# A change to a kernel

A Trainium2 kernel in Tile for eight cores. Each change is traced through the code before it is run; then its result is given, and at the end why.

## The inputs

From the reference program:

~~~python
D_MODEL = 1024
BATCH = 1
SEQ = 256
DEPTH = 2
GRID_W = 64
NA_HEADS = 8
NA_HEAD_DIM = 64
NA_WIDTH = NA_HEADS * NA_HEAD_DIM
NA_KH_MAX = 8
NA_KW = 16
FN_GROUPS = 8
FN_GROUP_DIM = 64
FN_WIDTH = FN_GROUPS * FN_GROUP_DIM
LRU_BLOCKS = 8
LRU_BLOCK_DIM = 64
LRU_WIDTH = LRU_BLOCKS * LRU_BLOCK_DIM
LRU_C = 8.0
CONV_W = 4
CONV_PAD_LEFT = 2
N_BRANCH = 3
BRANCH_WIDTH = 512
SPLITS = [NA_WIDTH, 2 * NA_WIDTH, 3 * NA_WIDTH, 3 * NA_WIDTH + FN_WIDTH,
          3 * NA_WIDTH + FN_WIDTH + LRU_WIDTH, 3 * NA_WIDTH + FN_WIDTH + 2 * LRU_WIDTH]
IN_COLS = 3 * NA_WIDTH + FN_WIDTH + 2 * LRU_WIDTH + N_BRANCH * D_MODEL
D_FF = 3 * D_MODEL
N_EXPERTS = 8
TOP_K = 2
D_FF_EXPERT = D_FF // TOP_K
N_DENSE = (DEPTH + 1) // 2
N_MOE = DEPTH // 2
RMS_EPS = 1e-6
kernel_name = 'hybrid_na_fnet_rglru_moe_encoder'
_drawn_inputs = setup_float32
def setup_float32(seed: int = 0) -> dict:
    key = jax.random.key(0)
    ks = jax.random.split(key, 24)
    f32 = jnp.float32
    def nrm(kk, shape, scale):
        return jax.random.normal(kk, shape, f32) * scale
    a_c = jax.random.uniform(ks[11], (DEPTH, 2, LRU_WIDTH), f32, 0.9, 0.999)
    a_base = a_c ** (1.0 / LRU_C)
    lru_lambda = jnp.log(a_base) - jnp.log1p(-a_base)
    return {
        'x': nrm(ks[0], (BATCH, SEQ, D_MODEL), 1.0),
        'norm_mix_g': 1.0 + nrm(ks[1], (DEPTH, D_MODEL), 0.02),
        'w_in': nrm(ks[2], (DEPTH, D_MODEL, IN_COLS), D_MODEL ** -0.5),
        'b_in': nrm(ks[3], (DEPTH, IN_COLS), 0.02),
        'na_rpb': nrm(ks[4], (DEPTH, NA_HEADS, 2 * NA_KH_MAX - 1, 2 * NA_KW - 1), 0.02),
        'conv_w': nrm(ks[5], (DEPTH, CONV_W, LRU_WIDTH), CONV_W ** -0.5),
        'conv_b': nrm(ks[6], (DEPTH, LRU_WIDTH), 0.02),
        'lru_wa': nrm(ks[7], (DEPTH, 2, LRU_BLOCKS, LRU_BLOCK_DIM, LRU_BLOCK_DIM), LRU_BLOCK_DIM ** -0.5),
        'lru_ba': nrm(ks[8], (DEPTH, 2, LRU_WIDTH), 0.02),
        'lru_wx': nrm(ks[9], (DEPTH, 2, LRU_BLOCKS, LRU_BLOCK_DIM, LRU_BLOCK_DIM), LRU_BLOCK_DIM ** -0.5),
        'lru_bx': nrm(ks[10], (DEPTH, 2, LRU_WIDTH), 0.02),
        'lru_lambda': lru_lambda,
        'w_branch': nrm(ks[12], (DEPTH, N_BRANCH, BRANCH_WIDTH, D_MODEL), BRANCH_WIDTH ** -0.5),
        'w_out': nrm(ks[13], (DEPTH, D_MODEL, D_MODEL), D_MODEL ** -0.5),
        'norm_ffn_g': 1.0 + nrm(ks[14], (DEPTH, D_MODEL), 0.02),
        'ffn_w_gu': nrm(ks[15], (N_DENSE, D_MODEL, 2 * D_FF), D_MODEL ** -0.5),
        'ffn_w_down': nrm(ks[16], (N_DENSE, D_FF, D_MODEL), D_FF ** -0.5),
        'router_w': nrm(ks[17], (N_MOE, D_MODEL, N_EXPERTS), D_MODEL ** -0.5),
        'moe_w_gu': nrm(ks[18], (N_MOE, N_EXPERTS, D_MODEL, 2 * D_FF_EXPERT), D_MODEL ** -0.5),
        'moe_w_down': nrm(ks[19], (N_MOE, N_EXPERTS, D_FF_EXPERT, D_MODEL), D_FF_EXPERT ** -0.5),
        'final_g': 1.0 + nrm(ks[20], (D_MODEL,), 0.02),
    }
def setup_float32(seed=0):
    import zlib
    import numpy as np
    out = dict(_drawn_inputs(seed))
    spreads = {}
    factors = {'na_rpb': 14.599, 'lru_ba': 26.001, 'lru_bx': 7.631, 'final_g': 8.692}
    for name, (base, spread) in spreads.items():
        noise = np.random.default_rng([zlib.crc32(name.encode()), seed]).standard_normal(out[name].shape)
        drawn = base * np.exp(spread * noise) if base else spread * noise
        out[name] = __import__('jax').numpy.asarray(drawn.astype(out[name].dtype))
    for name, factor in factors.items():
        out[name] = (out[name] * factor).astype(out[name].dtype)
    return out
def setup_inputs():
    return {k: jnp.asarray(v).astype(jnp.bfloat16) for k, v in setup_float32(0).items()}
~~~

## The kernel

This version passes the check below. Parts that the changes do not touch are left out, as marked.

~~~python
import contextlib
import numpy as np
import concourse.bass as bass
from concourse import mybir
BF = mybir.dt.bfloat16
F16 = mybir.dt.float16
F32 = mybir.dt.float32
ALU = mybir.AluOpType
AF = mybir.ActivationFunctionType
RG = [list(range(8))]
ALL = ("core_a", "core_b", "hbm")
CAP = 96
def input_shard_spec():
    return {
        "na_rpb": (None, ALL, None, None),
        "conv_w": (None, None, ALL),
        "conv_b": (None, ALL),
        "lru_wa": (None, None, ALL, None, None),
        "lru_wx": (None, None, ALL, None, None),
        "lru_ba": (None, None, ALL),
        "lru_bx": (None, None, ALL),
        "lru_lambda": (None, None, ALL),
# ... lines 23 to 45 left out
def kernel(tc, ins, outs):
    nc = tc.nc
    out = outs[0]
    T = _tables()
    dr = {k: nc.inline_tensor(v, name="tbl_" + k) for k, v in T.items()}
    pid = nc.partition_id()
    with contextlib.ExitStack() as es:
# ... lines 53 to 57 left out
        def W(shape, dt, name, tag=None):
            return wp.tile(shape, dt, name=name, tag=tag or name)
        def S(shape, dt, name, bufs=1, tag=None):
            return ap.tile(shape, dt, name=name, tag=tag or name, bufs=bufs)
        def PS(shape=(128, 512), dt=F32):
            return pp.tile(list(shape), dt, name="bank", tag="bank")
        es.enter_context(tc.manual_schedule(engines={mybir.EngineType.PE, mybir.EngineType.Pool}))
        sy, sc, ve, po, pe = nc.sync, nc.scalar, nc.vector, nc.gpsimd, nc.tensor
        def after(dma, inst):
            tc.add_manual_dep(dma.ins, inst.ins.name,
                              mybir.DependencyInfo(mybir.DependencyClass.Sync, mybir.DependencyReason.DATA))
        one16 = W([128, 128], F16, "one16")
        po.memset(one16[:], 1.0)
        identb = W([128, 128], BF, "identb")
        ident = W([128, 128], F16, "ident")
        def where(out_, in_, pattern, base, mult, op, fill=0.0):
            po.affine_select(out=out_, in_=in_, pattern=pattern, compare_op=op, fill=fill, base=base, channel_multiplier=mult)
        where(identb[:], one16[:], [[-1, 128]], 0, 1, ALU.is_equal)
        where(ident[:], one16[:], [[-1, 128]], 0, 1, ALU.is_equal)
        xt = S([128, 2, 1024], BF, "xt", tag="rcv")
        for h in range(2):
            sy.dma_start(out=xt[:, h], in_=ins["x"][0, h * 128:h * 128 + 128, :])
        gn = W([128, 2, 8], BF, "gn")
        sc.dma_start(out=gn[:], in_=ins["norm_mix_g"].rearrange("l (p s) -> p l s", s=8))
        wa = [W([128, 8, 7, 64], BF, f"wa{l}") for l in range(2)]
        wg = [W([128, 8, 3, 128], BF, f"wg{l}") for l in range(2)]
        wb, wo = {}, {}
        SEG = {"q": 0, "k": 1, "v": 2, "uf": 3, "ux": 4, "ug": 5}
        PLACE = [("ux", 0), ("q", 2), ("uf", 3), ("k", 4), ("ug", 5), ("v", 6)]
        win = [ins["w_in"][l].rearrange("(p s) c -> p s c", s=8) for l in range(2)]
        def load_wa(l, nm):
            pl = dict(PLACE)[nm]
            return sy.dma_start(out=wa[l][:, :, pl, :], in_=win[l][:, :, bass.ds(pid * 64 + SEG[nm] * 512, 64)])
        def load_wg(l, k):
            return sy.dma_start(out=wg[l][:, :, k, :], in_=win[l][:, :, bass.ds(pid * 128 + 3072 + k * 1024, 128)])
        def load_wb(l):
            wb[l] = W([128, 3, 4, 128], BF, f"wb{l}", tag="wb")
            return sy.dma_start(out=wb[l][:], in_=ins["w_branch"][l].rearrange("k (p s) c -> p k s c", s=4))
        def load_wo(l):
            wo[l] = W([128, 8, 128], BF, f"wo{l}", tag="wo")
            return sy.dma_start(out=wo[l][:], in_=ins["w_out"][l].rearrange("(p s) c -> p s c", s=8))
# ... lines 99 to 101 left out
        def load_lrp(j, nm):
            po.dma_start(out=lrp[:, j, :], in_=ins[nm].rearrange("l a d -> (a d) l"))
        load_lrp(0, "lru_lambda")
        for h in range(2):
            po.dma_start(out=cw[h * 64:h * 64 + 64], in_=ins["conv_w"].rearrange("l t d -> d l t"))
        braw = W([128, 2, 2, 64], BF, "braw")
        for j, nm in enumerate(("lru_wa", "lru_wx")):
            po.dma_start(out=braw[:, j], in_=ins[nm].rearrange("l a o c d -> (a o c) l d"))
        for j, nm in ((1, "lru_ba"), (2, "lru_bx")):
            load_lrp(j, nm)
# ... lines 112 to 120 left out
        def load_rb(l):
            return sy.dma_start(out=rb[:, l], in_=bass.AP(rpt, l * 465 + 4 * 31 - 48, [[1, 64], [31, 7], [1, 64]]))
# ... lines 123 to 158 left out
        def mgu_load(m, q, b):
            o = b * 1536 + m * 256
            return lambda: sy.dma_start(out=mgu[:, q * 4:q * 4 + 4, o:o + 256], in_=mgv[:, q * 4:q * 4 + 4, o:o + 256])
# ... lines 162 to 171 left out
        def mdn_load(e, i, n):
            def go():
                if e + i == 0:
                    t = [W([128, 6, 1024], BF, "mdna", tag="fgu"), W([128, 3, 1024], BF, "mdnb", tag="fdn"), W([128, 3, 1024], BF, "mdnc", tag="wg0")]
                    mdn.extend([(t[0], i) for i in range(6)] + [(t[1], i) for i in range(3)] + [(t[2], i) for i in range(3)])
                t, j = mdn[i]
                return sy.dma_start(out=t[:, j:j + n, e * 512:e * 512 + 512], in_=mdv[:, i:i + n, e * 512:e * 512 + 512])
            return go
        late += [mdn_load(e, i, n) for e in range(2) for i, n in ((0, 3), (3, 3), (6, 3), (9, 2), (11, 1))]
        late += [lambda: sy.dma_start(out=fg[:], in_=ins["final_g"][bass.ds(pid * 128, 128)].rearrange("(o c) -> o c", o=1).to_broadcast([128, 128]))]
        def release(n, inst):
            for _ in range(n):
                if late:
                    after(late.pop(0)(), inst)
# ... lines 186 to 190 left out
        ve.tensor_copy(gnf[:], gn[:, 0, :])
        om = S([128, 256], F32, "om")
        ve.memset(om[:, 0:1], 1.0)
        uxp = S([128, 259], F16, "uxp")
        ve.memset(uxp[:], 0.0)
        bd = W([128, 2, 2, 128], BF, "bd")
        ve.memset(bd[:], 0.0)
        def behind(second, first):
            tc.add_manual_dep(second.ins, first.ins.name,
                              mybir.DependencyInfo(mybir.DependencyClass.NoSync, mybir.DependencyReason.DATA))
        turn = [0]
        st = {}
        def entry(*dsts):
            turn[0] += 1
            cm = tc.collective(replica_groups=RG, shared_outs=list(dsts), sems=len(dsts), stream=("even", "odd")[turn[0] % 2])
            return cm, cm.__enter__()
        def bcast(*jobs, entered=None):
            cm, cc = entered or entry(*[j[0] for j in jobs])
            incs = []
            for i, (dst, src, pattern, sizes, form) in enumerate(jobs):
                incs.append(cc.remote_dma_broadcast_einops(dst, src, remote_sem=cc.sems[i], sizes=sizes, **{form: pattern}))
            for i, j in enumerate(jobs):
                cc.wait_inc(cc.sems[i], incs[i], acquire=[j[0]])
            cm.__exit__(None, None, None)
        def r_pow(ms, ims):
            rc = S([128, 2], F32, "rc")
            po.tensor_tensor(rc[:], ms[:], half[:], ALU.pow)
            return ms, rc, ims
        def r_diag(ms, rc, want_rms):
            dr_ = S([128, 2, 128], F16, "dr")
            for h in range(2):
                st["dr"] = ve.tensor_scalar(dr_[:, h, :], ident[:], rc[:, h:h + 1], None, ALU.mult)
            if not want_rms:
                return dr_, None
            rm_ = S([128, 2], F32, "rmsc")
            ve.tensor_tensor(rm_[:], ms[:], rc[:], ALU.mult)
            dm = S([128, 2, 128], F16, "dm")
            for h in range(2):
                st["dm"] = ve.tensor_scalar(dm[:, h, :], ident[:], rm_[:, h:h + 1], None, ALU.mult)
            return dr_, dm
        def r_spread(dr_):
            pr = PS()
            pe.matmul(pr[:, 0:256], one16[:], dr_[:].rearrange("p a b -> p (a b)"), start=True, stop=True)
            r = S([128, 256], F32, "r")
            sc.activation(r[:], pr[:, 0:256], AF.Copy)
            return pr, r
        def scaled(hown, gcol):
            hg = S([128, 256], F32, "hg")
            po.tensor_scalar(hg[:], hown[:], gcol[0], None, ALU.mult)
            return hg
        def residual(pds, hown, hg, gcol, n, mm, busy, meanwhile=None):
            hn = S([128, 256], F32, "hown", bufs=2)
            sso = S([128, 2], F32, "sso")
            xg = S([128, 2, 8, 128], F16, "xg", bufs=2)
            pss = PS()
            jobs = []
            sqs = []
            for t in range(2):
                mm(t)
                tok = slice(t * 128, t * 128 + 128)
                x16 = S([128, 128], F16, f"x16{t}", bufs=2)
                ix = ve.scalar_tensor_tensor(x16[:], pds[t][:, 0:128], gcol[1], hg[:, tok], ALU.mult, ALU.add)
                behind(ve.scalar_tensor_tensor(hn[:, tok], pds[t][:, 0:128], 0.5, hown[:, tok], ALU.mult, ALU.add), ix)
                sq = S([128, 128], BF, f"sqo{t}")
                sc.activation(sq[:], hn[:, tok], AF.Square)
                sqs.append(sq)
                jobs.append((xg[:, t], x16[:], "R (d s) f -> S (R d) s f", {"s": 8}, "repeat"))
            fill(busy, 4)
            fill(x16[:], 2, 128)
            for t in range(2):
                pe.matmul(pss[:, t:t + 1], sqs[t][:], ones[:, 0:1], start=True, stop=True)
            release(n, ve.tensor_scalar(sso[:], pss[:, 0:2], 1.0 / 1024, 1e-6 / 8, ALU.mult, ALU.add))
            ssa = S([128, 8, 2], F32, "ssa")
            jobs.append((ssa[:], sso[:], "R p f -> S p R f", None, "repeat"))
            bcast(*jobs)
            if meanwhile is not None:
                meanwhile()
                fill(x16[:], 2, 128)
            else:
                fill(x16[:], 12, 128)
            ms = S([128, 2], F32, "ms")
            ims = ve.tensor_reduce(ms[:], ssa[:].rearrange("p r h -> p h r"), axis=mybir.AxisListType.X, op=ALU.add)
            return xg, r_pow(ms, ims), hn
        scrap = pw.tile([128, 512], F32, name="scrap")
        def fill(src, n, w=256):
            for _ in range(n):
                pe.matmul(scrap[:, 0:w], ident[0:src.shape[0], :], src, start=True, stop=True)
        def mixer(l, xg, rcs, st, gcol, n0, n1, n2, n3, hook):
            w = wa[l]
            ms, rc, _ = rcs
            def half(ps, c0, t):
                for s in range(8):
                    lh = w[:, s, c0:c0 + 2, :].rearrange("p a b -> p (a b)")
                    i_ = pe.matmul(ps[:, t * 128:t * 128 + 128], lh, xg[:, t, s, :], start=(t == 0 and s == 0), stop=False)
                return i_
            def whole(ps, c0):
                for s in range(8):
                    lh = w[:, s, c0:c0 + 2, :].rearrange("p a b -> p (a b)")
                    i_ = pe.matmul(ps[:, 0:256], lh, xg[:, :, s, :], start=(s == 0), stop=False)
                return i_
            def close(ps, c0):
                lh = brep[:, l, c0:c0 + 2, :].rearrange("p a b -> p (a b)")
                for h in range(2):
                    pe.matmul(ps[:, h * 128:h * 128 + 128], lh, dm[:, h, :], start=False, stop=(h == 1))
            def value(h):
                for s in range(8):
                    pe.matmul(pv[:, h, 0:64], xg[:, h, s, :], w[:, s, 6, :], start=(h == 0 and s == 0), stop=False)
            def close_value():
                for h in range(2):
                    pe.matmul(pv[:, h, 0:64], dm[:, h, :], brep[:, l, 6, :], start=False, stop=(h == 1))
            def conv():
                pc = PS()
                for h, sl, fl in ((0, slice(2, 258), slice(0, 64)), (1, slice(256, 0, -1), slice(64, 128))):
                    ve.tensor_tensor(uxp[fl, sl], p3[fl, 0:256], r[fl], ALU.mult)
                for t in range(4):
                    pe.matmul(pc[:, 0:256], dg[:, l, t, :], uxp[:, t:t + 256], start=(t == 0), stop=(t == 3))
                return pc
            p3 = PS()
            p1 = PS()
            p2 = PS()
            pv = PS((128, 2, 256))
            if l == 0:
                drd, dm = rr0
                prep_bias(0)
                spin(6)
                release(n0, whole(p3, 0))
                pr, r = r_spread(drd)
                spin(3)
                close(p3, 0)
                whole(p1, 2)
                close(p1, 2)
                hook(0)
                pc = conv()
                hook(1)
            else:
                release(n0, half(p3, 0, 0))
                half(p1, 2, 0)
                half(p3, 0, 1)
                half(p1, 2, 1)
                drd, dm = r_diag(ms, rc, True)
                pr, r = r_spread(drd)
                close(p3, 0)
                close(p1, 2)
                whole(p2, 4)
                close(p2, 4)
                pc = conv()
            c = S([128, 256], F16, "c")
            qf = S([128, 256], F16, "qf")
            kg = S([128, 256], F16, "kg")
            prr = PS((128, 2, 256))
            pS = PS((128, 2, 256))
            def gates_in():
                for j in range(2):
                    pe.matmul(prr[:, j, :], bd[:, j, l, :], c[:], start=True, stop=True)
            def scores():
                for qt in range(2):
                    pe.matmul(pS[:, qt, :], qf[0:64, qt * 128:qt * 128 + 128], kg[0:64, :], start=True, stop=True)
            if l == 0:
                ic_ = ve.tensor_scalar(c[:], pc[:, 0:256], cbf[:, l:l + 1], None, ALU.add)
                gates_in()
                whole(p2, 4)
                close(p2, 4)
                behind(ve.tensor_tensor(qf[:], p1[:, 0:256], r[:], ALU.mult), ic_)
                ve.tensor_tensor(kg[:], p2[:, 0:256], r[:], ALU.mult)
                scores()
            else:
                ve.tensor_tensor(qf[:], p1[:, 0:256], r[:], ALU.mult)
                ve.tensor_tensor(kg[:], p2[:, 0:256], r[:], ALU.mult)
                ic_ = ve.tensor_scalar(c[:], pc[:, 0:256], cbf[:, l:l + 1], None, ALU.add)
                scores()
                gates_in()
            value(0)
            value(1)
            close_value()
            yAB = S([128, 4, 2, 256], F16, "yAB")
            yC = S([128, 4, 256], F16, "yC")
            ent = entry(yAB[:], yC[:])
            u = kg[64:128, :]
            u2 = S([128, 256], F32, "u2")
            sc.activation(u2[64:128], u, AF.Square, scale=0.044715 ** 0.5)
            tr = S([128, 256], F32, "tr")
            sc.activation(tr[:], prr[:, 0, :], AF.Tanh, scale=0.5, bias=lbh[:, 1, l:l + 1])
            a = S([128, 256], F32, "a")
            a2 = S([128, 256], F32, "a2")
            def decay():
                ia = sc.activation(a[:], tr[:], AF.Exp, scale=nsp4[:, l:l + 1], bias=nsp4[:, l:l + 1])
                po.tensor_tensor(a2[:], a[:], a[:], ALU.mult)
                return ia
            if l == 0:
                decay()
            vt = S([128, 2, 64], F16, "vt")
            sm = S([128, 2, 256], F32, "sm")
            mx = S([128, 2], F32, "mx")
            nm = S([128, 2], F32, "nm")
            pr_ = S([128, 2, 256], F16, "pr_")
            sums = S([128, 2], F32, "sums")
            for qt in range(2):
                j = 2 - 2 * qt
                ism = ve.tensor_tensor_reduce(sm[:, qt, :], pS[:, qt, :], bias8[:, l, j:j + 4, :].rearrange("p a b -> p (a b)"), 1.0, -3e38, ALU.add, ALU.max, mx[:, qt:qt + 1])
                if qt:
                    behind(ism, inm)
                inm = ve.tensor_scalar(nm[:, qt:qt + 1], mx[:, qt:qt + 1], -0.125, None, ALU.mult)
                iex = sc.activation(pr_[:, qt, :], sm[:, qt, :], AF.Exp, scale=0.125, bias=nm[:, qt:qt + 1], accum_out=sums[:, qt:qt + 1])
            behind(ve.scalar_tensor_tensor(u2[64:128], u2[64:128], 1.0, u, ALU.add, ALU.mult), inm)
            th = S([128, 256], F32, "th")
            if l:
                ia = decay()
                behind(ia, iex)
                iex = ia
            ith = sc.activation(th[:], tr[:], AF.Tanh, scale=sp4[:, l:l + 1], bias=sp4[:, l:l + 1])
            behind(ith, iex)
            tg = S([128, 256], F32, "tg")
            itg = sc.activation(tg[64:128], u2[64:128], AF.Tanh, scale=0.7978845608028654)
            behind(itg, ith)
            ti = S([128, 256], F32, "ti")
            behind(sc.activation(ti[:], prr[:, 1, :], AF.Tanh, scale=0.5, bias=lbh[:, 2, l:l + 1]), itg)
            pA = PS((128, 2, 256))
            for j, tail in enumerate((cds, ncds)):
                pe.matmul(pA[:, j, 0:128], qf[64:128, 0:128], cds[64:128, :], start=True, stop=False)
                pe.matmul(pA[:, j, 0:128], qf[64:128, 128:256], tail[64:128, :], start=False, stop=True)
            behind(ve.tensor_copy(vt[:], pv[:, :, 0:64]), inm)
            fa = S([128, 2, 128], F16, "fa")
            behind(ve.tensor_copy(fa[:], pA[:, :, 0:128]), inm)
            yab = S([64, 2, 256], F16, "yab")
            gs = S([128, 3, 256], F32, "gs")
            def gate(k, pg=None, span=range(8)):
                pg = pg or PS()
                for s in span:
                    pe.matmul(pg[:, 0:256], wg[l][:, s, k, :], xg[:, :, s, :], start=(s == 0), stop=(s == 7))
                return pg, lambda: ve.tensor_tensor(gs[:, k, :], pg[:, 0:256], r[:], ALU.mult)
            _, gate0 = gate(0)
            p16 = S([128, 2, 256], F16, "p16")
            for qt in range(2):
                ve.reciprocal(sums[:, qt:qt + 1], sums[:, qt:qt + 1])
                ip = ve.tensor_scalar(p16[:, qt, :], pr_[:, qt, :], sums[:, qt:qt + 1], None, ALU.mult)
            pB = PS()
            for o in range(2):
                for j in range(2):
                    pe.matmul(pB[0:64, o:256:2], fa[:, o, j * 64:j * 64 + 64], seq[:, j, o, :], start=(j == 0), stop=(j == 1))
            iy1 = ve.tensor_copy(yab[:, 1, :], pB[0:64, 0:256])
            behind(iy1, ip)
            pT = PS((128, 2, 256), F16)
            for qt in range(2):
                for kt in range(2):
                    pe.transpose(pT[:, kt, qt * 128:qt * 128 + 128], p16[:, qt, kt * 128:kt * 128 + 128], ident[:])
            pg1, _ = gate(1, span=range(6))
            pTs = S([128, 2, 256], F16, "pTs")
            for kt in range(2):
                ip = ve.tensor_scalar(pTs[:, kt, :], pT[:, kt, :], rc[:, kt:kt + 1], None, ALU.mult)
                behind(ip, iy1)
            iom = ve.scalar_tensor_tensor(om[:, 1:256], a2[:, 1:256], 1.0, th[:, 1:256], ALU.add, ALU.mult)
            behind(iom, ip)
            py = PS()
            for kt in range(2):
                pe.matmul(py[0:64, 0:256], vt[:, kt, :], pTs[:, kt, :], start=(kt == 0), stop=(kt == 1))
            mul = S([128, 256], F32, "mul")
            imul = sc.activation(mul[:], om[:], AF.Sqrt, scale=0.25)
            warm = S([1, 1], F32, "warm")
            iw = sc.activation(warm[:], cbf[0:1, 0:1], AF.Tanh)
            behind(iw, imul)
            _, gate1 = gate(1, pg1, range(6, 8))
            ic = S([128, 256], F32, "ic")
            iic = ve.scalar_tensor_tensor(ic[:], ti[:], 1.0, c[:], ALU.add, ALU.mult)
            behind(iic, iom)
            iy2 = ve.tensor_copy(yab[:, 0, :], py[0:64, 0:256])
            behind(iy2, iic)
            bt = S([128, 256], F32, "bt")
            ibt = ve.tensor_tensor(bt[:], mul[:], ic[:], ALU.mult)
            behind(ibt, iy2)
            hs = S([128, 256], F16, "hs")
            ihs = ve.tensor_tensor_scan(hs[:], a[:], bt[:], 0.0, ALU.mult, ALU.add)
            gl = S([128, 256], F32, "gl")
            behind(ve.scalar_tensor_tensor(gl[64:128], tg[64:128], 1.0, u, ALU.add, ALU.mult), ihs)
            _, gate2 = gate(2)
            pH = PS()
            pe.matmul(pH[64:128, 0:256], ii[:, 0, :], hs[:], start=True, stop=False)
            pe.matmul(pH[64:128, 0:256], ii[:, 1, :], hs[:, ::-1], start=False, stop=True)
            yc = S([128, 256], F16, "yc")
            iyc = ve.tensor_tensor(yc[64:128], pH[64:128, 0:256], gl[64:128], ALU.mult)
            release(n1, iyc)
            ig0 = gate0()
            behind(ig0, iyc)
            ig1 = gate1()
            behind(ig1, ig0)
            behind(gate2(), ig1)
            st["yc"] = iyc
            hook(2)
            bcast((yAB[:], yab[:], "R (d s) b f -> S (R d) s b f", {"s": 4}, "repeat"),
                  (yC[:], yc[64:128], "R (d s) f -> S (R d) s f", {"s": 4}, "repeat"), entered=ent)
            hg = scaled(st["hown"], gcol())
            gt = S([128, 3, 256], F16, "gt")
            for k in range(3):
                behind(sc.activation(gt[:, k, :], gs[:, k, :], AF.Tanh, scale=0.5, bias=bgh[:, l, k:k + 1]), iw)
            fill(hs[:], 6)
            pk = [PS((128, 4, 128)) for t in range(2)]
            pk2 = [PS() for t in range(2)]
            mall = S([128, 2, 8, 128], F16, "mall")
            m = S([128, 2, 3, 128], F16, "m")
            toks = [slice(t * 128, t * 128 + 128) for t in range(2)]
            def branch(t, k):
                for s in range(4):
                    rhs = yC[:, s, toks[t]] if k == 2 else yAB[:, s, k, toks[t]]
                    dst = pk2[t][:, 0:128] if k == 2 else pk[t][:, k, :]
                    pe.matmul(dst, wb[l][:, k, s, :], rhs, start=(s == 0), stop=(s == 3))
            for t in range(2):
                branch(t, 0)
                branch(t, 1)
            branch(0, 2)
            branch(1, 2)
            def gated(t):
                return ve.scalar_tensor_tensor(m[:, t, 0:2], gt[:, 0:2, toks[t]], 1.0, pk[t][:, 0:2, :], ALU.add, ALU.mult)
            def gated2(t):
                return ve.scalar_tensor_tensor(m[:, t, 2], gt[:, 2, toks[t]], 1.0, pk2[t][:, 0:128], ALU.add, ALU.mult)
            def add(t, k):
                return ve.tensor_tensor(m[:, t, 0, :], m[:, t, 0, :], m[:, t, k, :], ALU.add)
            im = gated(0)
            for step in (lambda: gated(1), lambda: add(0, 1), lambda: gated2(0), lambda: add(1, 1), lambda: add(0, 2), lambda: gated2(1), lambda: add(1, 2)):
                nxt = step()
                behind(nxt, im)
                im = nxt
            jobs = [(mall[:, t], m[:, t, 0, :], "R (d s) f -> S (R d) s f", {"s": 8}, "repeat") for t in range(2)]
            release(n2, im)
            bcast(*jobs)
            fill(m[:, 0, 0, :], 20, 128)
            pds = [PS() for t in range(2)]
            def mm(t):
                for s in range(8):
                    pe.matmul(pds[t][:, 0:128], wo[l][:, s, :], mall[:, t, s, :], start=(s == 0), stop=(s == 7))
            return residual(pds, st["hown"], hg, gcol(), n3, mm, hs[:])
        ssum = S([128, 2], F32, "ssum")
        sqj = S([128, 1024], BF, "sqj", tag="part")
        sqk = S([128, 1024], BF, "sqk", tag="mall")
        isq = sc.activation(sqj[:], xt[:, 0, :], AF.Square, accum_out=ssum[:, 0:1])
        ve.tensor_tensor_reduce(sqk[:], xt[:, 1, :], xt[:, 1, :], 1.0, 0.0, ALU.mult, ALU.add, ssum[:, 1:2])
        ms0 = S([128, 2], F32, "ms")
        rcs0 = r_pow(ms0, ve.tensor_scalar(ms0[:], ssum[:], 1.0 / 1024, 1e-6, ALU.mult, ALU.add))
        xg = S([128, 2, 8, 128], F16, "xg", bufs=2)
        def spin(n):
            for _ in range(n):
                pe.matmul(scrap[:, 0:128], ones[:], ones[:], start=True, stop=True)
        spin(24)
        SB = ((0, 1, 2), (3, 4, 5), (6, 7))
        pxs = [PS((128, 4, 2, 128), BF) for _ in SB]
        for h in range(2):
            for px, ss_ in zip(pxs, SB):
                for k, s in enumerate(ss_):
                    pe.transpose(px[:, k, h, :], xt[:, h, s:1024:8], identb[:])
        spin(2)
        for b, (px, ss_) in enumerate(zip(pxs, SB)):
            for k, s in enumerate(ss_):
                if b == 0 or s == 6:
                    behind(sc.activation(xg[:, :, s, :], px[:, k], AF.Copy, scale=gnf[:, s:s + 1]), isq)
                else:
                    ie = ve.tensor_scalar(xg[:, :, s, :], px[:, k], gnf[:, s:s + 1], None, ALU.mult)
                    behind(ie, rcs0[2])
                    if s == 5:
                        behind(ve.tensor_copy(wa[0][:, :, 1, :], wa[0][:, :, 0, :]), ie)
        ab = W([128, 2], F32, "ab")
        sp4 = W([128, 2], F32, "sp4")
        nsp4 = W([128, 2], F32, "nsp4")
        sv = W([128, 2], F32, "sv")
        def softplus_head():
            ve.scalar_tensor_tensor(ab[:], lrp[:, 0, :], -1.0, lrp[:, 0, :], ALU.mult, ALU.min)
            ve.tensor_scalar(sp4[:], lrp[:, 0, :], -4.0, 0.0, ALU.mult, ALU.max)
            ew = W([128, 2], F32, "ew")
            sc.activation(ew[:], ab[:], AF.Exp)
            den = W([128, 2], F32, "den")
            behind(ve.tensor_scalar(den[:], ew[:], 2.0, None, ALU.add), st["dm"])
            return ew, den
        def softplus_tail(ew, den):
            ve.reciprocal(den[:], den[:])
            ve.tensor_tensor(sv[:], ew[:], den[:], ALU.mult)
            s2 = W([128, 2], F32, "s2")
            ve.tensor_tensor(s2[:], sv[:], sv[:], ALU.mult)
            poly = W([128, 2], F32, "poly")
            ve.tensor_scalar(poly[:], s2[:], 1.0 / 13, None, ALU.mult)
            for cc in (11, 9, 7, 5, 3):
                ve.scalar_tensor_tensor(poly[:], poly[:], 1.0 / cc, s2[:], ALU.add, ALU.mult)
            ve.scalar_tensor_tensor(poly[:], poly[:], 1.0, sv[:], ALU.add, ALU.mult)
            ve.scalar_tensor_tensor(sp4[:], poly[:], 8.0, sp4[:], ALU.mult, ALU.add)
            ve.tensor_scalar(nsp4[:], sp4[:], -1.0, None, ALU.mult)
        rr0 = r_diag(rcs0[0], rcs0[1], True)
        softplus_tail(*softplus_head())
        cwf = W([128, 2, 4], F16, "cwf")
        po.tensor_copy(cwf[0:64], cw[0:64])
        po.tensor_copy(cwf[64:128], cw[64:128, :, ::-1])
        dg = W([128, 2, 4, 128], F16, "dg")
        def make_dg(l, eng):
            return eng.tensor_tensor(dg[:, l], ident[:].rearrange("p (o c) -> p o c", o=1).to_broadcast([128, 4, 128]),
                                     cwf[:, l, :].rearrange("p (t o) -> p t o", o=1).to_broadcast([128, 4, 128]), ALU.mult)
        make_dg(0, po)
        for a in range(2):
            po.tensor_copy(bd[a * 64:a * 64 + 64, :, :, a * 64:a * 64 + 64], braw[a * 64:a * 64 + 64])
        where(flip[:], one16[0:64, 0:64], [[1, 64]], -63, 1, ALU.is_equal)
        cbf = W([128, 2], F32, "cbf")
        po.tensor_copy(cbf[:], cb[:])
        lbh = W([128, 3, 2], F32, "lbh")
        po.tensor_scalar(lbh[:], lrp[:], 0.5, None, ALU.mult)
        bgh = W([128, 2, 3], F32, "bgh")
        brep = W([128, 2, 7, 64], BF, "brep")
        bias8 = W([128, 2, 6, 64], F32, "bias8")
        def prep_bias(l):
            pb = PS()
            for nm, pl in PLACE + [("ux", 1)]:
                pe.matmul(pb[:, pl * 64:pl * 64 + 64], ones[0:1, :], brow[0:1, l, SEG[nm], :], start=True, stop=True)
            sc.activation(brep[:, l].rearrange("p a b -> p (a b)"), pb[:, 0:448], AF.Copy)
        def prep_rpb(l):
            prb = PS((128, 8, 64))
            for h in range(2):
                pe.matmul(prb[h * 64:h * 64 + 64, 0:6, :].rearrange("p a b -> p (a b)"), flip[:], rb[:, l, 1 - h:7 - h, :].rearrange("p a b -> p (a b)"), start=True, stop=True)
            ve.scalar_tensor_tensor(bias8[:, l], prb[:, 0:6, :], 8.0, msk[:].rearrange("p (o c) -> p o c", o=1).to_broadcast([128, 6, 64]), ALU.mult, ALU.add)
        gow = W([128, 2, 2], F32, "gow")
        goh = W([128, 2, 2], F32, "goh")
        def hook0(i):
            if i == 0:
                po.tensor_scalar(ii[:].rearrange("p a b -> p (a b)"), ident[:], 0.5, None, ALU.mult)
                po.memset(msk[:], 0.0)
                for h in range(2):
                    ph = slice(h * 64, h * 64 + 64)
                    where(msk[ph, 0:48], msk[ph, 0:48], [[1, 48]], 8, -1, ALU.is_ge, -1e30)
                    where(msk[ph, 16:64], msk[ph, 16:64], [[-1, 48]], -8, 1, ALU.is_gt, -1e30)
                po.tensor_scalar(ncds[:], cds[:], -1.0, None, ALU.mult)
            elif i == 1:
                prep_rpb(0)
            else:
                hown = S([128, 256], F32, "hown", bufs=2)
                px = PS((128, 4, 256), BF)
                for h in range(2):
                    pe.transpose(px[:, 0, h * 128:h * 128 + 128], xt[:, h, bass.ds(pid * 128, 128)], identb[:])
                behind(ve.tensor_copy(hown[:], px[:, 0, :]), st["yc"])
                po.tensor_copy(gow[:], gor[:])
                po.tensor_scalar(goh[:], gor[:], 0.5, None, ALU.mult)
                po.tensor_scalar(bgh[:], bgr[:], 0.5, None, ALU.mult)
                st["hown"] = hown
        xg, rcs, hown = mixer(0, xg, rcs0, st, lambda: (gow[:, 0, 0:1], goh[:, 0, 0:1]), 1, 3, 2, 8, hook0)
        ms, rc, _ = rcs
        acts = []
        jobs = []
        pgu = {}
        for i in range(3):
            pgu[i] = [PS((128, 2, 256)) for _ in range(1 + i // 2)]
            for t in range(2):
                for j in range(2):
                    for s in range(8):
                        if i == 0:
                            pe.matmul(pgu[0][0][:, j, t * 128:t * 128 + 128], fgu[:, s, j, i:384:3], xg[:, t, s, :],
                                      start=(t == 0 and j == 0 and s == 0), stop=(t == 1 and j == 1 and s == 7))
                        elif i == 2:
                            pe.matmul(pgu[2][t][:, j, 0:128], fgu[:, s, j, i:384:3], xg[:, t, s, :],
                                      start=(j == 0 and s == 0), stop=(j == 1 and s == 7))
                        elif t:
                            pe.matmul(pgu[1][0][:, j, :], fgu[:, s, j, i:384:3], xg[:, :, s, :],
                                      start=(j == 0 and s == 0), stop=(j == 1 and s == 7))
            if i == 0:
                pr, r = r_spread(r_diag(ms, rc, False)[0])
                where(lt[:], one16[:], [[1, 128]], 0, -1, ALU.is_gt)
                gcol = (gow[:, 1, 1:2], goh[:, 1, 1:2])
                hg = scaled(hown, gcol)
                po.iota(iota[:], pattern=[[1, 288]], base=0, channel_multiplier=0, allow_small_or_imprecise_dtypes=True)
            gu = S([128, 2, 256], F16, "gu", bufs=2)
            tg = S([128, 256], F16, "tgf", bufs=2)
            gg = S([128, 256], F16, "gg", bufs=2)
            act = S([128, 256], F16, f"act{i}")
            aall = S([128, 8, 256], F16, f"aall{i}", tag=("part", "rcv", "mall")[i])
            acts.append(aall)
            for tok in ((slice(0, 256),) if i < 2 else (slice(0, 128), slice(128, 256))):
                n = tok.stop - tok.start
                igu = ve.tensor_tensor(gu[:, :, tok], pgu[i][tok.start // 128][:, :, 0:n], r[:, tok].rearrange("p (o c) -> p o c", o=1).to_broadcast([128, 2, n]), ALU.mult)
                if i or tok.start:
                    behind(igu, im)
                sc.activation(tg[:, tok], gu[:, 0, tok], AF.Tanh, scale=0.5)
                ve.scalar_tensor_tensor(gg[:, tok], tg[:, tok], 1.0, gu[:, 0, tok], ALU.add, ALU.mult)
                im = ve.tensor_tensor(act[:, tok], gg[:, tok], gu[:, 1, tok], ALU.mult)
                jobs.append((aall[:, :, tok], act[:, tok], "R p f -> S p R f", None, "repeat"))
# ... lines 665 to 668 left out
        def down(i, t):
            for s in range(8):
                pe.matmul(pds[t][:, 0:128], fdn[:, s, i, :], acts[i][:, s, t * 128:t * 128 + 128], start=(i == 0 and s == 0), stop=(i == 2 and s == 7))
# ... lines 672 to 674 left out
        def mm(t):
            if t:
                down(1, 1)
            down(2, t)
        def next_layer():
            prep_bias(1)
            prep_rpb(1)
            behind(make_dg(1, ve), im)
            behind(ve.tensor_copy(wa[1][:, :, 1, :], wa[1][:, :, 0, :]), im)
# ... lines 684 to 692 left out
        for h in range(2):
            for s in range(8):
                im = pe.matmul(pl[h][:, 0:8], xg[:, h, s, :], rw[:, s, :], start=(s == 0), stop=(s == 7))
            for q in range(2):
                pt = PS((128, 4, 256), F16)
                for s in range(4):
                    pe.transpose(pt[:, s, 0:128], xg[:, h, 4 * q + s, :], ident[:])
                if not (h and q):
                    sc.activation(xtok[:, h, 4 * q:4 * q + 4], pt[:, :, 0:128], AF.Copy)
            ve.tensor_tensor_reduce(lo[:, h, :], pl[h][:, 0:8], oh[:, h, :], 1.0, 0.0, ALU.mult, ALU.add, own[:, h:h + 1])
            imx = ve.max(m8[:, h, :], pl[h][:, 0:8])
# ... lines 704 to 713 left out
        pe.matmul(ppos[:, 2:3], ones[:], mk[:, 1:2], start=False, stop=True)
        fill(xg[:, 0, 0:2, :].rearrange("p a b -> p (a b)"), 10)
        pos = S([128, 2], F32, "pos")
        ve.tensor_copy(pos[:], ppos[:, 0:2])
# ... lines 718 to 722 left out
        def combine():
            behind(ve.tensor_scalar(d[:], own[:], 2.0, None, ALU.mult), st["pg"])
            ve.tensor_tensor(d[:], d[:], m8[:, :, 0], ALU.subtract)
            ve.tensor_tensor(d[:], d[:], m8[:, :, 1], ALU.subtract)
            ve.tensor_tensor(d[:], d[:], rc[:], ALU.mult)
            sc.activation(d[:], d[:], AF.Tanh, scale=0.5)
            ve.tensor_scalar(d[:], d[:], 0.25, 0.25, ALU.mult, ALU.add)
            ve.tensor_tensor(d[:], d[:], mk[:], ALU.mult)
        def gather(c0):
# ... lines 732 to 738 left out
            for b in range(2):
# ... lines 740 to 744 left out
                if b:
                    sc.activation(xsel[:, 4:8, :], pxs[:, :, 0:CAP], AF.Copy)
                else:
                    ve.tensor_copy(xsel[:, 0:4, :], pxs[:, :, 0:CAP])
            return xsel
        def scatter_matrix(c0, tag="pct"):
            pcw = S([128, 2, CAP], F16, "pcw")
            ppc = PS((128, 1024), F16)
            for h in range(2):
                ve.tensor_scalar(pcw[:, h, :], iota[:, c0:c0 + CAP], pos[:, h:h + 1], d[:, h:h + 1], ALU.is_equal, ALU.mult)
                pe.transpose(ppc[0:CAP, h * 128:h * 128 + 128], pcw[:, h, :], ident[:])
            pct = S([128, 256], F16, "pct", tag=tag)
            ve.tensor_copy(pct[0:CAP], ppc[0:CAP, 0:256])
            return pct
        def expert_up(xsel, tag="ae"):
            ae = S([128, 12, CAP], F16, "ae", tag=tag)
            for m in range(6):
# ... lines 762 to 766 left out
                t = S([128, 2, CAP], F16, "te", bufs=2)
                sc.activation(t[:], pm[:, 0:2, 0:CAP], AF.Tanh, scale=0.5)
                g2 = S([128, 2, CAP], F16, "g2", bufs=2)
                ve.scalar_tensor_tensor(g2[:], t[:], 1.0, pm[:, 0:2, 0:CAP], ALU.add, ALU.mult)
                ve.tensor_tensor(ae[:, 2 * m:2 * m + 2, :], g2[:], pm[:, 2:4, 0:CAP], ALU.mult)
            return ae
        def expert_down(ae, pct, put):
            pys = [PS() for _ in range(4)]
            yes = []
            def col(e, span):
                for i in span:
                    t, j = mdn[i]
                    for q in range(2):
                        o = e * 512 + q * 256
                        pe.matmul(pys[2 * e + q][0:CAP, 0:256], ae[:, i, :], t[:, j, o:o + 256], start=(i == 0), stop=(i == 11))
            def evict(e):
                ye = S([128, 512], F16, "ye", bufs=2)
                sc.activation(ye[0:CAP, 0:256], pys[2 * e][0:CAP, 0:256], AF.Copy)
                ve.tensor_copy(ye[0:CAP, 256:512], pys[2 * e + 1][0:CAP, 0:256])
                yes.append(ye)
            def spread(e):
                for h in range(2):
                    pq = PS()
                    pe.matmul(pq[:], pct[0:CAP, h * 128:h * 128 + 128], yes[e][0:CAP, :], start=True, stop=True)
                    put(e, h, pq)
# ... lines 792 to 800 left out
        h16 = S([128, 256], F16, "h16")
        po.tensor_copy(h16[:], hown[:])
        pz = scrap
        zo = S([128, 128], F32, "zo")
        pe.matmul(pz[:, 128:256], h16[:, 128:256], ident[:], start=True, stop=True)
        sc.activation(zo[:], pz[:, 128:256], AF.Copy)
        ae = expert_up(xsel)
        pct = scatter_matrix(0)
        parts = S([128, 8, 2, 128], F16, "parts")
        rcm = S([128, 8, 256], F16, "rcm", tag="rcv")
        def cols(t):
            return t[:].rearrange("p (a b) -> p a b", b=128)
        def put_copy(e, h, pq):
            if h:
                sc.activation(parts[:, 4 * e:4 * e + 4, h, :], cols(pq), AF.Copy)
            else:
                ve.tensor_copy(parts[:, 4 * e:4 * e + 4, h, :], cols(pq))
        pe.matmul(pz[:, 0:128], h16[:, 0:128], ident[:], start=True, stop=False)
        ET = mybir.EngineType
        n_own = nc.values_load(cnt[0:1, 0:1], engines=[ET.PE, ET.Activation, ET.DVE, ET.Pool, ET.SP], min_val=0, max_val=256)
        def put_add(e, h, pq):
            ve.tensor_tensor(parts[:, 4 * e:4 * e + 4, h, :], cols(pq), parts[:, 4 * e:4 * e + 4, h, :], ALU.add)
        with tc.If(n_own > CAP, preferred_fallthrough_block=False) as arm:
# ... lines 824 to 830 left out
            for _ in range(12):
                pe.matmul(pad[:, 0:128], ident[:], ident[:], start=True, stop=True)
        with arm.Else():
            expert_down(ae, pct, put_copy)
        bcast((rcm[:], parts[:].rearrange("p s h d -> p s (h d)"), "R p S f -> S p R f", None, "rearrange"))
        for q in range(8):
            pe.matmul(pz[:, 0:128], ident[:], rcm[:, q, 0:128], start=False, stop=(q == 7))
        zt = S([128, 4, 128], F16, "zt")
        z1 = S([128, 128], F32, "z1")
# ... lines 840 to 845 left out
        zf = S([128, 2, 128], F16, "zf")
        sc.activation(zz[:, 0, :], pz[:, 0:128], AF.Square, scale=1.0 / 32, accum_out=zs[:, 0:1])
        iz = ve.tensor_tensor_reduce(zz[:, 1, :], z1[:], z1[:], 1.0 / 1024, 0.0, ALU.mult, ALU.add, zs[:, 1:2])
        behind(ve.tensor_tensor(zf[:, 0, :], pz[:, 0:128], fg[:], ALU.mult), iz)
# ... lines 850 to 854 left out
        cm, cc = entry(zsa[:], zall[:, 0], zall[:, 1])
        srcs = [(zsa[:], zs[:]), (zall[:, 0], zf[:, 0]), (zall[:, 1], zf[:, 1])]
        incs = [cc.remote_dma_broadcast_einops(d_, s_, remote_sem=cc.sems[n], repeat="R p f -> S p R f") for n, (d_, s_) in enumerate(srcs)]
        cc.wait_inc(cc.sems[0], incs[0], acquire=[zsa[:]])
# ... lines 859 to 862 left out
        zr = S([128, 2], F32, "zr")
        po.tensor_tensor(zr[:], zm[:], half[:], ALU.pow)
        for h in range(2):
            cc.wait_inc(cc.sems[1 + h], incs[1 + h], acquire=[zall[:, h]])
            ve.tensor_scalar(fin[:, h, 0:6], zall[:, h, 0:6], zr[:, h:h + 1], None, ALU.mult)
            sc.activation(fin[:, h, 6:8], zall[:, h, 6:8], AF.Copy, scale=zr[:, h:h + 1])
            sy.dma_start(out=ov[h, :, 0:768], in_=fin[:, h, 0:6].rearrange("p r d -> p (r d)"))
        sc.dma_start(out=ov[:, :, 768:1024].rearrange("h p f -> p h f"), in_=fin[:, :, 6:8].rearrange("p h r d -> p h (r d)"))
        cm.__exit__(None, None, None)
~~~

## The check

Each version is built for the chip and then run in the instruction-level simulator with its race detector on. The run must end, and the outputs must be finite and agree with the reference within bounds. A version can fail by a data race, a semaphore race, a deadlock, NaN or inf, wrong values, a read of memory that it has not written, or a refusal by the build. The simulator fills memory that was never written with NaN and refuses most reads of bytes that still belong to an earlier tile. Tile gives a tile its slot at its first write; tiles of one tag take their slots in the order in which the code first writes them, while other ready work may be reordered; a deadlock over slots is found when the kernel is built.

## Change 1, to the kernel above

~~~diff
--- before.py
+++ after.py
@@ -444,10 +444,9 @@
             for kt in range(2):
                 pe.matmul(py[0:64, 0:256], vt[:, kt, :], pTs[:, kt, :], start=(kt == 0), stop=(kt == 1))
             mul = S([128, 256], F32, "mul")
-            imul = sc.activation(mul[:], om[:], AF.Sqrt, scale=0.25)
+            imul = po.tensor_scalar(mul[:], om[:], 0.25, 0.5, ALU.mult, ALU.pow)
             warm = S([1, 1], F32, "warm")
             iw = sc.activation(warm[:], cbf[0:1, 0:1], AF.Tanh)
-            behind(iw, imul)
             _, gate1 = gate(1, pg1, range(6, 8))
             ic = S([128, 256], F32, "ic")
             iic = ve.scalar_tensor_tensor(ic[:], ti[:], 1.0, c[:], ALU.add, ALU.mult)
~~~

### Trace

1. The hunks, in order.
 - `imul = sc.activation(mul[:], om[:], AF.Sqrt, scale=0.25)` becomes `imul = po.tensor_scalar(mul[:], om[:], 0.25, 0.5, ALU.mult, ALU.pow)`. The engine goes from ScalarE to GpSimd. `mul` and `om` remain `[128, 256]` F32 SBUF tiles; no tag, bank or shape changes.
 - `behind(iw, imul)` is deleted. It was an ordering edge between two ScalarE instructions. `imul` is then unused; `iw` is still used by the `gt` loop.

2. Is the formula the same? The old line gives sqrt(0.25·om). The new one multiplies by 0.25, then raises to 0.5. For om = 1.0 (column 0, from `ve.memset(om[:, 0:1], 1.0)`), both give 0.5. For om = 0.04, both give sqrt(0.01) = 0.1. The operand order is tile first, immediate second, as in `ve.tensor_scalar(sso[:], pss[:, 0:2], 1.0 / 1024, 1e-6 / 8, ALU.mult, ALU.add)`. The values are equal apart from rounding.

3. Can the base be negative, so that the power gives NaN? `iom` writes (a2 + 1)·th. `a2` is a square, so the first factor is at least 1. `th` is tanh(sp4·tr + sp4), and `tr` is itself a tanh, at least -1 in exact arithmetic. `sp4` is built from a maximum with zero plus 8·poly, with poly positive, so it is positive. The argument sp4·(1 + tr) is therefore nonnegative; even at tr = -1 the base is 0 and the result 0. With `lru_ba` scaled by 26.001 from 0.02, its bias spread is about 0.52, far from driving every gate to -1. A negative base would also have broken the former square root. No NaN follows.

4. Is each operand legal for GpSimd? The Trainium skill's PSUM page forbids that engine any PSUM operand. `om` is `S([128, 256], F32, "om")` and `mul` is `S([128, 256], F32, "mul")`, both SBUF. Immediate multiplication already appears in `po.tensor_scalar(lbh[:], lrp[:], 0.5, None, ALU.mult)`, and power on this engine in `po.tensor_tensor(rc[:], ms[:], half[:], ALU.pow)`. The two-op form with power as the second op has no printed GpSimd precedent; the Trainium skill does not say whether it is accepted. This stays a residual build risk. The immediate 0.5 does not touch the name `half`, which `mixer` rebinds to a local function.

5. Are the bytes of `om` written before the GpSimd read? Column 0 has the early memset; columns 1 to 255 have `iom` in each layer, ahead of the new line. Both are VectorE accesses seen by Tile, which generates the cross-engine wait. On the other side, `ibt` on VectorE reads `mul[:]` after the GpSimd write, again through the tile's history. In layer 1, rewriting om[:, 1:256] waits for layer 0's read, and rewriting `mul` waits for layer 0's `ibt`. No access is left unordered.

6. Can the fixed Pool order block? `manual_schedule` names PE and Pool. Near the new line the Pool sequence includes `a2` in `decay()`, the new `mul`, then the `hook(2)` instructions in layer 0 and `scaled`. `mul` waits for `iom`, which needs `a2` (earlier on Pool), `th` (ScalarE), and by its edge `ip`, the VectorE evacuation of `pT`. PE reaches `pT` through `p16`, the `pB` matmuls and earlier work; none of these needs `mul` or any later Pool instruction. `ihs`, `pH` and `iyc` come after `mul`. In layer 1, `decay()` runs later but still stands before the new line. No cycle appears. The collective is entered earlier, while its broadcast call follows `iyc`; its source values need `mul`, which precedes that call in code.

7. Does removing the edge leave `iw` unsafe? `warm` is written by `iw` and read by nobody; its input `cbf[0:1, 0:1]` was written by `po.tensor_copy(cbf[:], cb[:])`, a tracked dependency. It may move among ScalarE work, and `behind(sc.activation(gt[:, k, :], ...), iw)` still points forward. No data wait lived in the deleted edge, which was NoSync. With Sqrt gone here, the warm-up merely loses its timing purpose.

8. Is neighbouring GpSimd work exposed to the eight-core ordering rule? The Trainium skill says a Pool instruction reading partitions written by another core needs a wait. `a2`, `om` and `mul` are elementwise on the same partitions, and `om` comes from VectorE. Contention with VectorE on the shared port is a blocking lock and costs time only.

9. Weighing: no fault is followed to failure. The riskiest new access is the GpSimd write of `mul` read by VectorE; `ibt = ve.tensor_tensor(bt[:], mul[:], ic[:], ALU.mult)` takes it through a tracked tile, which closes it. The remaining doubt is build acceptance of the fused power. The forecast is a pass.

Verdict before the run: it passes the check (chance of passing: 85 in 100).

### Result

The version was refused by the build.

~~~text
AssertionError: tensor_scalar on nc.gpsimd: op0=mult and op1=pow must each be one of bypass, add, subtract, mult, max, min, is_equal, is_gt, is_ge, is_le, is_lt, the Pool engine's TENSOR_SCALAR op set (neuron-cc: NCC_IXCG966 "Instruction engine check failed (Pool)"; a bit-vector op pair is a Vector-engine-only form there, NCC_IBIR766). not_equal and the bit-vector ops run on nc.vector.tensor_scalar; divide, pow, mod and abs_max on neither engine's tensor_scalar
~~~

## Trying a fix

Step 4 raised this as its residual build risk. The message's op0=mult and op1=pow are the two operators of the new `imul` line; pow is in neither engine's `tensor_scalar` set. The repair needs GpSimd's `tensor_tensor` power, an exponent tile that avoids the shadowed `half`, and the 0.25 restored.

~~~diff
--- before.py
+++ after.py
@@ -192,4 +192,6 @@
         om = S([128, 256], F32, "om")
         ve.memset(om[:, 0:1], 1.0)
+        rootexp = W([128, 1], F32, "rootexp")
+        ve.memset(rootexp[:], 0.5)
         uxp = S([128, 259], F16, "uxp")
         ve.memset(uxp[:], 0.0)
@@ -445,5 +447,5 @@
                 pe.matmul(py[0:64, 0:256], vt[:, kt, :], pTs[:, kt, :], start=(kt == 0), stop=(kt == 1))
             mul = S([128, 256], F32, "mul")
-            imul = po.tensor_scalar(mul[:], om[:], 0.25, 0.5, ALU.mult, ALU.pow)
+            po.tensor_tensor(mul[:], om[:], rootexp[:].to_broadcast([128, 256]), ALU.pow)
             warm = S([1, 1], F32, "warm")
             iw = sc.activation(warm[:], cbf[0:1, 0:1], AF.Tanh)
@@ -455,5 +457,5 @@
             behind(iy2, iic)
             bt = S([128, 256], F32, "bt")
-            ibt = ve.tensor_tensor(bt[:], mul[:], ic[:], ALU.mult)
+            ibt = ve.scalar_tensor_tensor(bt[:], mul[:], 0.5, ic[:], ALU.mult, ALU.mult)
             behind(ibt, iy2)
             hs = S([128, 256], F16, "hs")
~~~

`r_pow` already runs a GpSimd `tensor_tensor` power, and `make_dg(0, po)` already gives GpSimd broadcast inputs. The square root of 0.25·om is 0.5 times that of om, so the factor 0.5 in `ibt` keeps the value. All operands are tracked SBUF tiles and the Pool order is unchanged. New risks are the two-dimensional broadcast of a one-column tile and its small SBUF need; both look slight. Chance of passing: 86 in 100.

The patched version passed the check.

The run confirms that GpSimd's `tensor_tensor` power with a broadcast exponent builds and that the outputs stay within the bounds; the patched version was not run on a chip. The patch cures the fault and keeps the root on GpSimd. It gives up the single fused instruction, since the factor moves into `ibt`, and adds a one-column tile. The scaling could instead stay on GpSimd, as a separate `tensor_scalar` with `ALU.mult` before the power.

## Why change 1 failed

Each op of a `tensor_scalar` on `nc.gpsimd` must be in the Pool engine's set for that instruction. The rule comes from the message. Shapes, values and order play no part in it. Before the change the line was a ScalarE activation with `AF.Sqrt`, to which this rule does not apply, and the printed GpSimd powers were safe because they are a different instruction, with the exponent in a tensor.

The trace in hindsight. Step 4 met the place and let it go. It joined two precedents, `lbh` with `ALU.mult` in `tensor_scalar` and `rc` with `ALU.pow` in `tensor_tensor`, although neither shows a power inside a `tensor_scalar`. It called the two-op form a residual build risk, yet step 9 forecast a pass.

The printed code gave a hint before the run: each GpSimd power in it is a `tensor_tensor` against `half[:]`, whose definition is not printed but whose name suggests a constant exponent, which an immediate could otherwise have carried. That suggests the immediate form was unavailable; it does not prove it.

Steps 5 to 8 were not tested by the first run, as no program was built. The patched version's pass agrees with their view that a power on GpSimd at this place brings no race and no deadlock, though its power instruction and its `ibt` differ from the ones they traced.

To carry over. When a change moves arithmetic to another engine or instruction, check each op against that exact instruction on that engine. `pow` in a GpSimd `tensor_tensor` is no evidence for `pow` in a GpSimd `tensor_scalar`.
